# A change to a kernel

A Trainium2 kernel in raw Bass. Each change is traced through the code before it is run; then its result is given, and at the end why.

## The inputs

From the reference program:

~~~python
D_MODEL = 1024
BATCH = 1
SEQ = 512
DEPTH = 2
HEAD_DIM = 64
N_EVEN = (DEPTH + 1) // 2
N_ODD = DEPTH // 2
NORM_EPS = 1e-6
D_FF = ((8 * D_MODEL // 3 + 255) // 256) * 256
POOL_WINDOWS = (2, 4, 8, 16)
POOL_GROUPS = len(POOL_WINDOWS)
POOL_WIDTH = D_MODEL // 4
POOL_GC = POOL_WIDTH // POOL_GROUPS
ATTN_Q_HEADS = (3 * D_MODEL // 4) // HEAD_DIM
ATTN_KV_HEADS = ATTN_Q_HEADS // 3
GQA_GROUP = ATTN_Q_HEADS // ATTN_KV_HEADS
WINDOW = 128
ATTN_BLOCK = 128
ROPE_THETA = 10000.0
EVEN_IN = POOL_WIDTH + (ATTN_Q_HEADS + 2 * ATTN_KV_HEADS) * HEAD_DIM
EVEN_MIX = POOL_WIDTH + ATTN_Q_HEADS * HEAD_DIM
CONV_CH = D_MODEL // 2
CONV_K = 31
SSM_INNER = D_MODEL
SSM_HEAD_DIM = 64
SSM_HEADS = SSM_INNER // SSM_HEAD_DIM
SSM_GROUPS = 4
SSM_STATE = 128
SSM_CONV = 4
SSM_CHUNK = 128
SSM_XBC = SSM_INNER + 2 * SSM_GROUPS * SSM_STATE
ODD_IN = 2 * CONV_CH + SSM_INNER + SSM_XBC + 2 * SSM_HEADS
ODD_MIX = CONV_CH + SSM_INNER
GRID_W = 64
Q_BLOCK = 128
EPS = 1e-6
def setup_inputs(seed=0):
    out = dict(first_inputs(seed))
    for name, value in second_inputs(seed + 1).items():
        if name != "x":
            out[name + "_2"] = value
    return out
def setup_inputs(seed=0):
    import zlib
    import numpy as np
    out = dict(_drawn_inputs(seed))
    spreads = {}
    factors = {'ev_sink': 8.0,
     'cv_ln_b': 4.383,
     'ssm_conv_b': 2.782,
     'q_norm_g_2': 7.412,
     'k_norm_g_2': 7.501,
     'q_a_norm_g_2': 5.779}
    for name, (base, spread) in spreads.items():
        noise = np.random.default_rng([zlib.crc32(name.encode()), seed]).standard_normal(out[name].shape)
        drawn = base * np.exp(spread * noise) if base else spread * noise
        out[name] = jnp.asarray(drawn.astype(out[name].dtype))
    for name, factor in factors.items():
        out[name] = (out[name] * factor).astype(out[name].dtype)
    return out
~~~

## The kernel

This version passes the check below. Parts that the changes do not touch are left out, as marked.

~~~python
from collections import namedtuple
from contextlib import ExitStack
import concourse.bass as bass
import numpy as np
from concourse import mybir
P = 128
S = 512
D = 1024
KD = D // P
F = 2816
NF = F // P
EPS = 1e-6
# ... lines 13 to 25 left out
ACCS = 5
# ... lines 27 to 75 left out
        self.tiles = 0
# ... lines 77 to 87 left out
    def at(self, name):
        return self.marks.get(name, 0)
    def copy(self):
        k = Counts()
        k.blocks, k.tiles, k.hidden, k.sums, k.squares = self.blocks, self.tiles, self.hidden, self.sums, self.squares
# ... lines 93 to 114 left out
        return self.early_tile + j if j < self.skip else self.tile + j - self.skip
class Chain:
    def __init__(self, eng, sem):
        self.eng, self.sem, self.n = eng, sem, 0
    def step(self, ins):
        self.n += 1
        ins.then_inc(self.sem, 1)
        return self.n
    def link(self, ins):
        self.eng.wait_ge(self.sem, self.step(ins))
def build(nc, t, stop=99):
    with ExitStack() as ctx:
        def sb(name, shape, dt=F32):
            return ctx.enter_context(nc.sbuf_tensor(name, shape, dt))
        def sem(name):
            return ctx.enter_context(nc.semaphore(name))
        def over(under, *tensors):
            with ExitStack() as same:
                return [same.enter_context(nc.sbuf_tensor(name, shape, dt)) for name, shape, dt in tensors]
        x = sb("x", [P, KD, S])
        y, = over("xh", ("y", [P, KD, S], F32))
        o_e, = over("xh, xl", ("o_e", [P, WEIGHTS, 640], F32))
        x_hi, = over("xh, xl", ("x_hi", [P, 8, 1024], F32R))
        xh = sb("xh", [P, KD, S], F32R)
        xl = sb("xl", [P, KD, S], F32R)
        w_raw, = over("w_lo", ("w_raw", [P, RING, 1024], F32))
        w_lo = sb("w_lo", [P, RING, 1024], F32R)
        w_hi = sb("w_hi", [P, RING, 1024], F32R)
        ident = sb("ident", [P, P])
        meancol = sb("meancol", [P, 6])
        gains = sb("gains", [P, 20, KD])
        stat = sb("stat", [P, 2, 48])
        red = sb("red", [P, 4, 12])
        tok = sb("tok", [P, 4, 6])
        sb("fill", [P, 48])
        sqsum = sb("sqsum", [P, S])
        tmp = sb("tmp", [P, 2, S])
        g_lo, = over("work", ("g_lo", [P, CONV_T, S], F32R))
        seventh_lo = over("work", ("work_gap", [P, 6, S], F32), ("seventh_lo", [P, 1024], F32R))[1]
        work = sb("work", [P, KD, S])
        sq = work[:, 6:8, :]
        factor = sqsum[:]
        sig, h = work[:, 0:2, :], work[:, 2:6, :]
# ... lines 158 to 164 stand in the diff
            ("e_nsink", [P, 6, 2], F32), ("e_mask", [P, 2, P], BF16), ("e_ident", [P, P], BF16), ("e_fill", [P, 64], BF16),
            ("e_pw", [P, 2, S], F32), ("e_u", [P, 2, S + 16], F32),
            ("e_a", [P, 2, S + 16], F32), ("e_qk", [P, 8, S], F32), ("e_v", [P, 2, S], F32),
            ("m_hi", [P, KD, S], F32R), ("m_lo", [P, KD, S], F32R))
        odd_fixed = [("o_tab", [P, 2 + 2 * P], F32), ("o_small", [P, 234], F32), ("o_a", [32, 2], F32),
                     ("o_r", [32, S], F32), ("o_dt", [P, 4, 32], F32), ("o_nr", [P, 4, 32], F32),
                     ("o_mask", [P, 2, P], BF16), ("identb", [P, P], BF16), ("o_r3", [96, S], BF16), ("o_part", [32, S], BF16),
                     ("o_pick", [96, 32], BF16), ("o_fill", [96, 96], BF16), ("o_x", [P, KD, S], F32), ("o_b", [P, SG, S], F32),
                     ("o_c", [P, SG, S], F32)]
        o_tab, o_small, o_a, o_r, o_dt, o_nr, o_mask, identb, o_r3, o_part, o_pick, _, o_x, o_b, o_c, o_xt, o_z, o_g, o_cv = over(
            "hh", *odd_fixed, ("o_xt", [P, 4, D], F32), ("o_z", [P, KD, S], F32), ("o_g", [P, CONV_T, S], F32),
            ("o_cv", [P, CONV_T, S], F32))
        y_lo, _, z_hi, g_hi = over("hh", *[(n + "_", s, d) for n, s, d in odd_fixed[:-2]], ("y_lo", [P, 2, SG, S], F32R),
                                   ("gap1", [P, 4, D], F32), ("z_hi", [P, KD, S], F32R), ("g_hi", [P, CONV_T, S], F32R))[-4:]
        o_y = over("hh", *[(n + "__", s, d) for n, s, d in odd_fixed], ("gap1_", [P, 4, D], F32), ("o_y", [P, KD, S], F32))[-1]
        o_at, o_bt, o_ct, o_kt = (work[:, 6, q * P:(q + 1) * P] for q in range(4))
        o_ln = work[:, 7, 0:P]
        o_sum, o_product = sqsum[:], tmp[:]
        tab2 = [("b_tab", [P, 4 * S + 2 * P], F32), ("b_small", [P, 64], F32)]
        head2 = [("c_hi", [P, QR + KR, S], F32R), ("c_lo", [P, QR + KR, S], F32R)]
        mid2 = [("b_qk", [P, RAWS, S], F32), ("b_va", [P, S], F32), ("b_partner", [P, 2, S], F32)]
        b_tab, b_small, c_hi, c_lo, b_qk, b_va, b_partner, b_qn, b_qr, b_kn, b_kr, b_vb = over(
            "hh", *tab2, *head2, *mid2, ("b_qn", [P, 4, S], F32), ("b_qr", [P, 2, S], F32), ("b_kn", [P, 4, S], F32),
            ("b_kr", [P, S], F32), ("b_vb", [P, 4, S], F32))
        hi_a = over("hh", ("hi_a", [P, 4, S], F32R))[0]
        hi_b = over("hh", ("b_gap", [P, 4 * S + 2 * P + 64], F32), ("b_gap2", [P, 2 * (QR + KR) * S], F32),
                    ("b_gap3", [P, (RAWS + 3) * S], F32), ("b_gap4", [P, 15 * S], F32), ("hi_b", [P, 5, S], F32R))[-1]
        qk_lo, _, qn_lo, _, kn_lo = over("hh", *[(n + "_l", s, d) for n, s, d in tab2 + head2], ("qk_lo", [P, RAWS, S], F32R),
                                         ("qk_gap", [P, 3 * S], F32), ("qn_lo", [P, 4, S], F32R), ("qr_gap", [P, 2 * S], F32),
                                         ("kn_lo", [P, 4, S], F32R))[4:]
        (ya_hi, ya_lo, b_turned, yb_hi, yb_lo, mm_hi, mm_lo) = over(
            "hh", *[(n + "_", s, d) for n, s, d in tab2], ("ya_hi", [P, 4, S], F32R), ("ya_lo", [P, 4, S], F32R),
            ("b_turned", [P, 2, S], F32), ("yb_hi", [P, 4, S], F32R), ("yb_lo", [P, 4, S], F32R),
            ("mm_hi", [P, KD, S], F32R), ("mm_lo", [P, KD, S], F32R))[2:]
        c_raw = over("hh", *[(n + "__", s, d) for n, s, d in tab2 + head2 + mid2], ("c_raw", [P, QR + KR, S], F32))[-1]
        hidden = [("ph", [P, 8, S], F32R), ("pl", [P, 8, S], F32R), ("sh", [P, 4, 3 * HALF], F32R), ("sl", [P, 4, 3 * HALF], F32R)]
        ph, pl, sh, sl, extra_lo, y_tok = over("hh", *hidden, ("extra_lo", [P, 7, 1024], F32R), ("y_tok", [P, 4, D], F32))
        extra_raw = over("hh", *[(n + "_", s, d) for n, s, d in hidden], ("extra_raw", [P, 7, 1024], F32))[-1]
        hh = sb("hh", [P, NF, S], F32R)
        hl = sb("hl", [P, NF, S], F32R)
        with ExitStack() as same:
            scores = [same.enter_context(nc.psum_tensor(f"scores{i}", [P, 2, S], F32)) for i in range(2)]
# ... lines 207 to 209 left out
        bank = [ctx.enter_context(nc.psum_tensor(f"bank{i}", [P, S], F32)) for i in range(8)]
# ... lines 211 to 214 left out
        blocks_done, acc_drained = sem("blocks_done"), sem("acc_drained")
# ... lines 216 to 221 left out
        dve_step = sem("dve_step")
# ... lines 223 to 231 left out
        side_done, raw_copied, rotated = sem("side_done"), sem("raw_copied"), sem("rotated")
        partner_moved = [sem(f"partner_moved{i}") for i in range(2)]
# ... lines 234 to 266 left out
        def drained(n):
            return ACCS + n + 1
# ... lines 269 to 293 left out
        def round_to(act, n):
            for g in range(rounded[0], min(n, len(widths))):
# ... lines 296 to 302 left out
                act.activation(hi_of(g, whole(g)), src, ACT.Copy).then_inc(w_rounded, 1)
                rounded[0] = g + 1
        def round_piece(act, g, at, width):
# ... lines 306 to 309 left out
            ins = act.activation(hi_of(g, part), raw_of(g, part), ACT.Copy)
            if at + width == widths[g]:
                ins.then_inc(w_rounded, 1)
# ... lines 313 to 315 left out
        def rest_block(pool, g):
# ... lines 317 to 323 left out
            for at in range(0, widths[g], PIECE):
                part = slice(at, min(at + PIECE, widths[g]))
                ins = pool.tensor_tensor(lo_of(g, part), raw_of(g, part), hi_of(g, part).bitcast(F32), ALU.subtract)
            ins.then_inc(w_rest, 1)
        def idle_pe(pe, to, n):
            for _ in range(n):
                pe.matmul(to[:, 0:P], ident[:], ident[:], start=True, stop=True, skip_group_check=True)
# ... lines 331 to 339 left out
        def sum_squares(pe, src, first, mean=0, to=STAT):
            for n in range(4):
                mm = pe.matmul(bank[to][:, n:n + 1], src[:, n * P:(n + 1) * P], meancol[:, mean:mean + 1],
                               start=first and n == 0, stop=True, skip_group_check=True)
            mm.then_inc(squares_summed, 1)
        def spread(pe, c, to=SPREAD):
            pe.wait_ge(rstd_ready, c.norms + 1)
            for n in range(4):
                mm = pe.transpose(bank[to][:, n * P:(n + 1) * P], stat[:, 1, n:n + 1].to_broadcast([P, P]), ident[:])
# ... lines 349 to 383 left out
        def tail_pe(pe, k, e, parts):
            T, g = k.tiles, k.blocks
            for h in range(2):
                pe.wait_ge(acc_drained, acc_free(T + h))
                n = 0
                for b, (hi, lo) in enumerate(parts):
                    if h == 0:
                        pe.wait_ge(w_rest, rest_done(g + b))
                    for q in range(len(hi)):
# ... lines 393 to 396 left out
                        mm = three(pe, bank[(T + h) % ACCS][:, 0:HALF], g + b, q, hi[q][:, half(h)], lo[q][:, half(h)],
# ... lines 398 to 405 left out
        def tail_square_act(act, c, e, h):
            act.wait_ge(*((half_done, e.at("half")) if h == 0 else (blocks_done, block_done(e.blocks - 1))))
            src = bank[(e.tiles - 2 + h) % ACCS][:, 0:HALF]
            act.activation(sq[:, 1, half(h)], src, ACT.Square).then_inc(y_squared, 1)
        def tail_copy_dve(dve, e, h, y):
            src = bank[(e.tiles - 2 + h) % ACCS][:, 0:HALF]
            dve.wait_ge(y_squared, e.at("ysq") - 1 + h)
            dve.tensor_copy(y[:, KD - 1, half(h)], src).then_inc(acc_drained, 1)
        def grow_dve(dve, ch, e, gain, y, low):
# ... lines 415 to 417 left out
            def scaled(i):
# ... lines 419 to 423 left out
                at[i] = ch.step(dve.scalar_tensor_tensor(
                    out=tmp[:, i // 2 % 2, half(i % 2)], in0=y[:, k, half(h)], scalar=gains[:, gain, k:k + 1],
                    in1=bank[SPREAD + h][:, 0:HALF], op0=ALU.mult, op1=ALU.mult))
            scaled(0)
            for i in range(2 * KD):
                h, k = divmod(i, KD)
                dve.wait_ge(dve_step, at[i])
                dve.tensor_tensor(x[:, k, half(h)], x[:, k, half(h)], tmp[:, i // 2 % 2, half(i % 2)], ALU.add)\
# ... lines 432 to 443 left out
        def pre_dve(dve, ch, e, gain, mode, prev):
# ... lines 445 to 461 left out
            for k in range(1, KD):
                ins = dve.tensor_tensor(sqsum[:], work[:, 0, :] if k == 1 else sqsum[:], work[:, k, :], ALU.add)
                if k < KD - 1:
                    ch.link(ins)
                else:
                    ins.then_inc(x_added, 1)
            rstd(dve, c)
            ch.link(dve.tensor_copy(factor, bank[SPREAD][:]))
        def pre_act(act, e, gain, mode, ends=None):
            c, L = e.copy(), e.blocks
# ... lines 472 to 480 left out
            for i in range(2 * KD):
# ... lines 482 to 486 left out
                act.activation(xh[:, k, half(h)], x[:, k, half(h)], ACT.Copy, scale=gains[:, gain, k:k + 1])\
                   .then_inc(xh_ready, 1)
                act.activation(work[:, k, half(h)], x[:, k, half(h)], ACT.Square).then_inc(x_squared, 1)
# ... lines 490 to 501 left out
                if i == (3 if first else 1):
                    round_to(act, L + OPEN)
                if i == KD:
                    round_to(act, L + (FIRST if first else FIRST - 1))
                if i == 2 * KD - 3:
                    round_to(act, L + FIRST)
            round_to(act, L + RING)
            std(act, c, 1)
        def pre_pe(pe, e, mode, opened):
            B, T = e.blocks, e.tiles
# ... lines 512 to 519 left out
            def high(i, tiles):
                h, k = divmod(i, KD)
                for j in tiles:
                    out, cols = bank[(T + j) % ACCS][:, half(h)], slice(k * P, (k + 1) * P)
                    pe.matmul(out, hi_of(B + j, cols), xh[:, k, half(h)], start=k == 0, stop=False)
                    pe.matmul(out, lo_of(B + j, cols), xh[:, k, half(h)], start=False, stop=False)
            def low(i, tiles):
                h, k = divmod(i, KD)
                pe.wait_ge(xl_ready, c.xn + i + 1)
                for j in tiles:
                    out, cols = bank[(T + j) % ACCS][:, half(h)], slice(k * P, (k + 1) * P)
# ... lines 531 to 555 left out
            for j in range(opened, FIRST):
                pe.wait_ge(acc_drained, acc_free(T + j))
                pe.wait_ge(w_rest, rest_done(B + j))
                for k in range(KD):
# ... lines 560 to 564 left out
                    mm = three(pe, bank[(T + j) % ACCS][:], B + j, k, xh[:, k, :], xl[:, k, :], k == 0, k == KD - 1)
# ... lines 566 to 582 left out
        def squares_pool(pool, ch, src, which, ready, done=None):
            for k in which:
# ... lines 585 to 589 left out
                ins = pool.tensor_tensor(sqsum[:], sqsum[:], sq[:, k % 2, :], ALU.add)
                if done is not None and k == which[-1]:
                    ins.then_inc(done, 1)
                else:
                    ch.link(ins)
        def norm_dve(dve, c, src, gain, to):
            dve.wait_ge(spread_ready, c.norms + 1)
            def scaled(k):
                if k >= 2:
                    dve.wait_ge(xl_ready, c.xn + k - 1)
                dve.scalar_tensor_tensor(
                    out=tmp[:, k % 2, :], in0=src[:, k, :], scalar=gain(k),
                    in1=bank[to][:], op0=ALU.mult, op1=ALU.mult).then_inc(xn_ready, 1)
            scaled(0)
            for k in range(KD):
# ... lines 605 to 607 left out
                dve.tensor_tensor(xl[:, k, :], tmp[:, k % 2, :], xh[:, k, :].bitcast(F32), ALU.subtract)\
# ... lines 609 to 625 left out
        def y_dve(dve, c, m, blk):
            dve.wait_ge(blocks_done, block_done(blk))
            dve.tensor_copy(y[:, m, :], bank[(c.tiles + m) % ACCS][:]).then_inc(acc_drained, 1)
# ... lines 629 to 637 left out
        def row_act(act, e, q, g, t):
            n, row = 2 * e.at("tok") + 4 * g, 2 * g + t
            junk = tmp[:].rearrange("p a s -> p (a s)")
# ... lines 641 to 663 left out
        def scale_row_act(act, e, g, t):
# ... lines 665 to 667 left out
            act.activation(y_tok[:, row, cols], y_tok[:, row, cols], ACT.Copy, scale=tok[:, row, 4:5]).then_inc(tok_scaled, 1)
# ... lines 669 to 699 left out
        def parts(kind, c):
            found, at, tile, pair = [], c.blocks, c.tiles, c.hidden // 2
            early = early_tile = skip = 0
            for p, nf in enumerate(PARTS[kind]):
# ... lines 704 to 708 left out
                at, tile, pair = q.down + len(DOWN_BLOCKS), q.out + ACCS, pair + q.pairs
# ... lines 710 to 716 left out
        def mlp_end(c, kind):
            last = parts(kind, c)[-1]
            c.blocks, c.tiles = last.down + len(DOWN_BLOCKS), last.out + ACCS
# ... lines 720 to 730 left out
        def out_bank(q, prod, g):
            n = out_tile(q.final, prod, g)
            return bank[STAT] if n is None else bank[(q.out + n) % ACCS]
# ... lines 734 to 834 left out
        def mlp_act(act, c, e, kind):
# ... lines 836 to 846 left out
            def round_pair(q, j):
# ... lines 848 to 850 left out
                act.activation(ph[:, 2 * j:2 * j + 2, :], h[:, at:at + 2, :], ACT.Copy).then_inc(pair_rounded, 1)
                act.wait_ge(pair_summed, 4 * pair + 4)
                act.activation(sh[:, j, :], s_raw, ACT.Copy).then_inc(pair_rounded, 1)
# ... lines 854 to 893 left out
        def mlp_dve(dve, c, kind):
# ... lines 895 to 908 left out
            def drain(q, prod, g):
                row, half_m = {1: (0, 0), 2: (0, 0), 3: (0, 1), 6: (0, 1), 5: (1, 1), 7: (1, 1), 4: (1, 0)}[prod]
                to = y_tok[:, 2 * g + row, half_m * S:(half_m + 1) * S]
# ... lines 912 to 916 left out
                if (g, row, half_m) in last:
                    dve.wait_ge(*last[g, row, half_m])
                    ins = dve.tensor_tensor(to, to, src, ALU.add)
                else:
                    ins = dve.tensor_copy(to, src)
                last[g, row, half_m] = read_wait(q, prod, g)
                ins.then_inc(last[g, row, half_m][0], 1)
# ... lines 924 to 940 left out
            def drain_up(q, n):
                if kind == "ffn":
# ... lines 943 to 945 left out
                    dve.tensor_tensor(sig[:, hn % 2, :], bank[q.acc(2 * n) % ACCS][:], factor, ALU.mult).then_inc(acc_drained, 1)
# ... lines 947 to 949 left out
                    dve.tensor_tensor(h[:, hn % 4, :], bank[q.acc(2 * n + 1) % ACCS][:], factor, ALU.mult).then_inc(acc_drained, 1)
# ... lines 951 to 953 left out
                else:
                    dve.wait_ge(blocks_done, block_done(q.block(n)))
                    dve.wait_ge(h_ready, hn - 1)
                    dve.scalar_tensor_tensor(out=sig[:, hn % 2, :], in0=bank[q.acc(n) % ACCS][:], scalar=0.0,
# ... lines 958 to 995 left out
        def stream_sp(sp, g, arr, n, at=None, then=None):
# ... lines 997 to 1010 left out
        def project(pe, c, tile, parts):
            pe.wait_ge(acc_drained, acc_free(tile))
            for b, (hi, lo) in enumerate(parts):
                products(pe, bank[tile % ACCS][:], take_block(pe, c), hi, lo, b == 0, b == len(parts) - 1)
# ... lines 1015 to 1029 left out
        def out_dve(dve, ch, c, nblk, g0, y, first=0):
            if first == 0:
                y_begin(dve, ch)
            for m in range(first, KD - 1):
                dve.wait_ge(blocks_done, block_done(g0 + nblk * m + nblk - 1))
                dve.tensor_copy(y[:, m, :], bank[(c.tiles + m) % ACCS][:]).then_inc(acc_drained, 1)
# ... lines 1036 to 1099 left out
        def attend_dve(dve, ch, c, units, turned, early=()):
# ... lines 1101 to 1139 left out
        def attend_act(act, c, units, turned, extra=()):
            n = len(units)
            for s in range(n + BEHIND + 2):
                if 0 <= s - BEHIND < n:
# ... lines 1144 to 1147 left out
                    act.activation(turned[g % 2][:, 0, 0:u["keys"]], bank[TURNED][:, 0:u["keys"]], ACT.Copy)\
                       .then_inc(copied_a, 1)
                if s < n:
# ... lines 1151 to 1157 left out
                    for side in range(2):
                        scale = u["scale"] if u["col"] is None else stat[:, 0, u["col"] + side:u["col"] + side + 1]
                        ins = act.activation(pbuf[:, g % 4, side, 0:u["keys"]], scores[g % 2][:, side, 0:u["keys"]], ACT.Exp,
                                             bias=r[:, 2 + side:3 + side], scale=scale,
                                             accum_out=r[:, 4 + side:5 + side])
                    ins.then_inc(probs_ready, 1)
# ... lines 1164 to 1166 left out
                if 0 <= e < n and units[e]["n"] == 3:
                    u, g, hd = units[e], c.units + e, c.heads + units[e]["head"]
                    act.wait_ge(attended, g + 1)
                    act.activation(u["hi"], bank[HEADS[hd % 2]][:], ACT.Copy).then_inc(head_rounded, 1)
# ... lines 1171 to 1199 left out
        even_turned = [tmp, e_u[:, :, 0:S]]
        e_vt = work[:, 0:2, :]
        def even_sp(sp, c):
            def tables():
                if c.blocks:
                    sp.wait_ge(blocks_done, block_done(c.blocks - 1))
                sp.dma_start(e_tab[:, 0:2432], t["tab_even"]).then_inc(tables_loaded, 16)
# ... lines 1207 to 1210 left out
        def even_end(c):
# ... lines 1212 to 1214 left out
            c.add("raw", 8)
            c.add("rotated", 8)
            attend_end(c, even_units())
            out_end(c)
        def even_pe(pe, c, e):
            k = Counts()
            k.blocks = c.blocks + FIRST
            for n, (kind, i) in list(enumerate(EVEN_TILES))[FIRST:]:
                tile = c.tiles + n
                out = bank[tile % ACCS][:]
                if kind in ("lin", "val"):
                    project(pe, k, tile, [xs_of(xh, xl, KD)])
                elif kind == "turn":
                    pe.wait_ge(acc_drained, acc_free(tile))
                    pe.wait_ge(acc_drained, drained(c.tiles + EVEN_TILES.index(("val", i))))
                    for m in range(4):
                        mm = pe.transpose(out[:, m * P:(m + 1) * P], e_vt[:, i, m * P:(m + 1) * P], ident[:])
                    mm.then_inc(side_done, 1)
                else:
                    pe.wait_ge(acc_drained, acc_free(tile))
                    pe.wait_ge(pooled, i + 1)
                    pe.wait_ge(tables_loaded, 48)
                    pe.matmul(out, e_wg[:, i, :], e_pw[:, i, :], start=True, stop=True).then_inc(side_done, 1)
            pe.wait_ge(acc_drained, drained(c.tiles + len(EVEN_TILES) - 1))
            pe.wait_ge(rotated, 8)
            units = even_units()
            B, T = c.blocks + 12, c.tiles + len(EVEN_TILES)
            def columns_of(ks):
                for q in ks:
                    for m in range(OPEN):
                        mm = three(pe, bank[(T + m) % ACCS][:], B + m, q, m_hi[:, q, :], m_lo[:, q, :],
                                   q == 0, q == KD - 1)
                        if q == KD - 1:
                            mm.then_inc(blocks_done, 1)
            def pooled_part():
                pe.wait_ge(head_split, c.heads + len(units) // 4 - 1)
                pe.wait_ge(pool_split, 2)
                pe.wait_ge(w_rest, rest_done(B + OPEN - 1))
                columns_of((0,))
            attend_pe(pe, c, units, even_turned, {len(units) + BEHIND - 1: pooled_part, len(units) + BEHIND: lambda: columns_of((1,))})
            pe.wait_ge(head_split, c.heads + len(units) // 4 - 1)
            columns_of(range(2, KD - 1))
            pe.wait_ge(head_split, c.heads + len(units) // 4)
            columns_of((KD - 1,))
            k.blocks, k.tiles = B + OPEN, T + OPEN
            out_pe(pe, k, e, [xs_of(m_hi, m_lo, KD)], OPEN)
        def even_act(act, c):
            g = c.blocks
            for n, (kind, i) in enumerate(EVEN_TILES):
                if kind in ("lin", "val"):
                    if n >= FIRST:
                        round_ahead(act, g)
# ... lines 1267 to 1280 stand in the diff
            attend_act(act, c, even_units(), even_turned)
            k = c.copy()
            k.tiles += len(EVEN_TILES)
            out_act(act, k, 1, c.blocks + 12, y)
        def even_dve(dve, ch, c):
            dve.wait_ge(tables_loaded, 48)
            def constants():
                ch.link(dve.tensor_scalar(e_nsink[:].rearrange("p j a -> p (j a)"), e_small[:, 2:14], -1.0, None, ALU.mult))
                ch.link(dve.tensor_copy(e_ident[:], ident[:]))
                ch.link(dve.tensor_copy(e_mask[:, 0, :], e_tab[:, 2 * S:2 * S + P]))
                ch.link(dve.tensor_copy(e_mask[:, 1, :], e_tab[:, 2 * S + 2 * P:2 * S + 3 * P]))
            def tables():
                for q in range(2):
                    ch.link(dve.tensor_tensor(e_tab[:, q * S:(q + 1) * S], e_tab[:, q * S:(q + 1) * S], bank[SPREAD][:], ALU.mult))
            side = c.at("side")
            def pools(i):
                dve.wait_ge(acc_drained, drained(c.tiles + 1))
                u, a, b = e_u[:, i, :], e_a[:, 0, :], e_a[:, 1, :]
                W = S + 16
                ch.link(dve.tensor_tensor(a[:, 1:W], u[:, 0:W - 1], u[:, 1:W], ALU.add))
                rows = slice(HD, P) if i == 0 else slice(0, P)
                ch.link(dve.tensor_tensor(b[rows, 2:W - 1], a[rows, 1:W - 2], a[rows, 3:W], ALU.add))
                if i == 1:
                    ch.link(dve.tensor_tensor(a[:, 4:W - 3], b[:, 2:W - 5], b[:, 6:W - 1], ALU.add))
                    ch.link(dve.tensor_tensor(b[HD:P, 8:W - 8], a[HD:P, 4:W - 12], a[HD:P, 12:W - 4], ALU.add))
                ch.link(dve.tensor_tensor(e_pw[0:HD, i, :], a[0:HD, 8:8 + S], e_tab[0:HD, 1408 + i * S:1408 + (i + 1) * S], ALU.mult))
                ch.link(dve.tensor_tensor(e_pw[HD:P, i, :], b[HD:P, 8:8 + S], e_tab[HD:P, 1408 + i * S:1408 + (i + 1) * S], ALU.mult))
                dve.tensor_tensor(e_pw[:, i, :], e_pw[:, i, :], u[:, 8:8 + S], ALU.subtract).then_inc(pooled, 1)
# ... lines 1309 to 1316 stand in the diff
                    continue
                n = EVEN_TILES.index((kind, i))
                src = bank[(c.tiles + n) % ACCS][:]
                if kind == "lin" and i < 2:
                    dve.wait_ge(blocks_done, block_done(c.blocks + i))
                    dve.tensor_tensor(e_u[:, i, 8:8 + S], src, factor, ALU.mult).then_inc(acc_drained, 1)
                    if i == 1:
                        tables()
                        ch.link(dve.memset(e_u[:, :, 0:8], 0.0))
                        ch.link(dve.memset(e_u[:, :, 8 + S:], 0.0))
                elif kind == "lin":
                    dve.wait_ge(raw_copied, c.at("raw") + i - 1)
                    dve.tensor_tensor(e_qk[:, i - 2, :], src, e_tab[:, 0:S], ALU.mult).then_inc(acc_drained, 1)
                    if i in (5, 7):
                        pools((i - 5) // 2)
                elif kind == "grp":
                    side += 1
                    dve.wait_ge(side_done, side)
                    dve.wait_ge(rotated, turns)
                    dve.tensor_scalar(tmp[:, i, :], src, e_small[:, i:i + 1], None, ALU.mult).then_inc(acc_drained, 1)
                    dve.wait_ge(pool_rounded, i + 1)
                    dve.tensor_tensor(m_lo[:, i, :], tmp[:, i, :], m_hi[:, i, :].bitcast(F32), ALU.subtract)\
                       .then_inc(pool_split, 1)
                    dve.wait_ge(pool_split, i + 1)
                elif kind == "turn":
                    side += 1
                    dve.wait_ge(side_done, side)
                    dve.tensor_copy(e_v[:, i, :], src).then_inc(acc_drained, 1)
                else:
                    dve.wait_ge(blocks_done, block_done(c.blocks + 10 + i))
                    dve.tensor_tensor(e_vt[:, i, :], src, factor, ALU.mult).then_inc(acc_drained, 1)
                    if i == 0:
                        constants()
            dve.wait_ge(acc_drained, drained(c.tiles + len(EVEN_TILES) - 1))
            dve.wait_ge(rotated, 8)
            attend_dve(dve, ch, c, even_units(), even_turned)
            k = c.copy()
            k.tiles += len(EVEN_TILES)
            out_dve(dve, ch, k, 1, c.blocks + 12, y)
        SIGN, BACK, MASK_F, MASK_B = 0, 1, 2, 2 + P
        CW, CB_, LG, LB, SW, SB, DS, NG, DTB, ALOG = 0, 124, 128, 132, 136, 200, 216, 224, 232, 233
        LAST = 2 * CONV_T + 25
# ... lines 1359 to 1371 left out
        DWC = 5
# ... lines 1373 to 1382 left out
        def odd_pool(pool, c):
# ... lines 1384 to 1423 left out
            for i in range(CONV_T):
                pool.tensor_tensor(o_cv[:, i, :], o_cv[:, i, :], tmp[:, 0, :], ALU.subtract).then_inc(centered, 1)
# ... lines 1426 to 1429 left out
            for i in range(CONV_T):
                pool.tensor_tensor(o_cv[:, i, :], o_cv[:, i, :], tmp[:, 1, :], ALU.mult).then_inc(normed, 1)
# ... lines 1432 to 1455 left out
        def scan_banks(T):
            free = [(T + i) % ACCS for i in range(ACCS)]
            return free[0:2], (free[2], free[4]), ((5, 6), (7, free[3]))
        def odd_pe(pe, c, e):
            k = c.copy()
            k.blocks += FIRST
            rows = work[0:32, 2, :]
            for at, (kind, n) in enumerate(ORDER_ODD):
                tile = c.tiles + at
                out = bank[tile % ACCS]
# ... lines 1466 to 1485 left out
            T = c.tiles + len(ORDER_ODD)
# ... lines 1487 to 1554 left out
            B = c.blocks + ODD_LINS
            first = [bank[(T + m) % ACCS][:] for m in range(2)]
# ... lines 1557 to 1583 left out
            for q in range(CONV_T + KD):
# ... lines 1585 to 1587 left out
                mm = three(pe, bank[(T + 2) % ACCS][:], B + 4 + b, at, hi[q], lo[q], q == 0, q == CONV_T + KD - 1)
# ... lines 1589 to 1591 left out
        def odd_act(act, c):
            act.wait_ge(odd_loaded, 32)
            act.activation(o_a[:, 0:1], o_small[0:32, ALOG:ALOG + 1], ACT.Exp).then_inc(a_ready, 1)
            B, T = c.blocks, c.tiles
            def product(q):
                if q >= 2:
                    act.wait_ge(conv_tap, q)
                act.activation(o_product[:, q % 2, :], o_g[:, 3, :], ACT.Copy, scale=tap_weight(3, TAPS[q + 1]))\
                   .then_inc(conv_product, 1)
            for at, (kind, n) in enumerate(ORDER_ODD):
                if kind == "turn":
                    half, q = divmod(n, 4)
                    act.wait_ge(turns_done, n + 1)
                    act.activation(o_xt[:, q, half * S:(half + 1) * S], bank[(T + at) % ACCS][:], ACT.Copy).then_inc(x_turned, 1)
                if kind != "lin":
                    continue
                tile = bank[(T + at) % ACCS][:]
                i = n - XBCS[0]
                if n in XBCS:
                    act.wait_ge(xbc_drained, i + 1)
                    act.activation(tile, work[:, 2 + i % 2, :], ACT.Identity, bias=o_small[:, SB + i:SB + i + 1],
# ... lines 1613 to 1620 left out
                if n in GLUS and GLUS.index(n) % 2 == 1:
                    i = GLUS.index(n) // 2
                    act.wait_ge(acc_drained, drained(T + at))
                    act.activation(work[:, i % 2, :], work[:, i % 2, :], ACT.Sigmoid).then_inc(glu_done, 1)
# ... lines 1625 to 1644 left out
            def round_y(j):
                act.wait_ge(gated, j + 1)
                act.activation(z_hi[:, j, :], o_x[:, j, :], ACT.Copy, scale=o_small[:, NG + j:NG + j + 1]).then_inc(y_rounded, 1)
            def gate_g(i):
# ... lines 1649 to 1651 left out
                act.activation(tmp[:, i % 2, :], o_cv[:, i, :], ACT.Silu, bias=o_small[:, LB + i:LB + i + 1],
                               scale=o_small[:, LG + i:LG + i + 1]).then_inc(g_silu, 1)
                act.wait_ge(g_silu, i + 1)
                act.activation(g_hi[:, i, :], tmp[:, i % 2, :], ACT.Copy).then_inc(g_rounded, 1)
            act.activation(red[:, 0, 11:12], meancol[:, 0:1], ACT.Exp)
            for i in range(CONV_T - 1):
                act.wait_ge(conv_made, i + 1)
                act.activation(o_cv[:, i, :], bank[DWC + i][:], ACT.Copy).then_inc(conv_copied, 1)
# ... lines 1660 to 1683 left out
            for j in range(KD):
                act.wait_ge(xn_ready, c.at("xnr") + j + 1)
                act.activation(xh[:, j, :], tmp[:, j % 2, :], ACT.Copy).then_inc(xh_ready, 1)
# ... lines 1687 to 1692 left out
        def odd_dve(dve, ch, c):
            B, T = c.blocks, c.tiles
# ... lines 1695 to 1704 left out
            def tap():
# ... lines 1706 to 1710 left out
                ins = conv(dve, i, j, bank[DWC + i][:])
                if j == TAPS[-1]:
                    ins.then_inc(conv_made, 1)
                else:
                    last[i] = ch.step(ins)
            A, Bq, C, Dq = (work[0:32, q, :] for q in (2, 3, 4, 5))
            side = c.at("side")
            for at, (kind, n) in enumerate(ORDER_ODD):
                src = bank[(T + at) % ACCS]
# ... lines 1720 to 1756 left out
                if n in GLUS:
                    i, gate = divmod(GLUS.index(n), 2)
                    dst = work[:, i % 2, :] if gate else o_g[:, i, :]
                    dve.tensor_tensor(dst, src[:], factor, ALU.mult).then_inc(acc_drained, 1)
                    if gate:
                        dve.wait_ge(glu_done, i + 1)
                        ins = dve.tensor_tensor(o_g[:, i, :], o_g[:, i, :], work[:, i % 2, :], ALU.mult)
                        if i < CONV_T - 1:
                            ch.link(ins)
                        else:
                            ins.then_inc(g_made, 1)
# ... lines 1768 to 1770 left out
                if n in XBCS:
# ... lines 1772 to 1778 left out
                    src = work[:, 2 + i % 2, :]
# ... lines 1780 to 1783 left out
                    for j, (a, b, d) in ((0, (2, S, -2)), (1, (1, S, -1)), (3, (0, S - 1, 1))):
# ... lines 1785 to 1787 left out
                        ins = dve.scalar_tensor_tensor(out=o[:, a:b], in0=src[:, a + d:b + d], scalar=w(j), in1=o[:, a:b],
                                                       op0=ALU.mult, op1=ALU.add)
                        if j < 3:
                            at = ch.step(ins)
                        else:
                            ins.then_inc(xbc_convolved, 1)
# ... lines 1794 to 1825 left out
            for s in range(1, n + LAG + 2, 2):
                if s == 4 * MEAN_K - 1:
                    dve.wait_ge(mean_ready, 1)
                    dve.tensor_copy(tmp[:, 0, :], bank[cb[MEAN_K % 2]][:]).then_inc(norm_copied, 1)
                elif s == 4 * SPREAD_K - 1:
                    dve.wait_ge(spread_ready, c.norms + 1)
                    dve.tensor_copy(tmp[:, 1, :], bank[cb[SPREAD_K % 2]][:]).then_inc(norm_copied, 1)
                if s < n:
# ... lines 1834 to 1838 left out
                    for part, cols in ((slice(0, wide), slice(st * P, S)), (slice(wide, 640), slice(0, (st + 1) * P))):
                        e, size = both[:, :, part], part.stop - part.start
                        ins = dve.tensor_tensor(e, e, bank[cb[u % 2]][:, cols].unsqueeze(1).broadcast_to([P, 2, size]), ALU.mult)
                    ins.then_inc(weighted, 1)
# ... lines 1843 to 1850 left out
            def split_g(i):
                dve.wait_ge(g_rounded, i + 1)
                dve.tensor_tensor(g_lo[:, i, :], tmp[:, i % 2, :], g_hi[:, i, :].bitcast(F32), ALU.subtract).then_inc(g_split, 1)
# ... lines 1854 to 1869 left out
            for m in range(2):
                ch.link(dve.tensor_copy(tmp[:, m, :], bank[STAT][:]))
                ch.link(dve.tensor_tensor(tmp[:, m, :], tmp[:, m, :], bank[(T2 + m) % ACCS][:], ALU.mult))
                dve.tensor_tensor(o_y[:, m, :], tmp[:, m, :], bank[7 - m][:], ALU.add).then_inc(acc_drained, 1)
# ... lines 1874 to 1891 left out
        def moves(layer, r):
            def pieces(item):
                return 4 if item[0] == "rot" else 8
            return 16 * (layer * sum(map(pieces, ROTS2[r % 2::2])) + sum(map(pieces, ROTS2[r % 2:r + 1:2])))
# ... lines 1896 to 1901 left out
        LATENTS = [(b_qn, qn_lo, 0, hi_b[:, 0, :]), (b_kn, kn_lo, 0, hi_b[:, 1, :]), (b_qn, qn_lo, 1, hi_b[:, 2, :]), (b_kn, kn_lo, 1, hi_b[:, 3, :]),
# ... lines 1903 to 1928 left out
        mix2_turned = [tmp, b_turned]
# ... lines 1930 to 1944 left out
        def mix2_end(c):
# ... lines 1946 to 1948 left out
            c.add("rotated", len(ROTS2))
# ... lines 1950 to 1961 left out
        def b_sq(q):
            return work[:, 3 + q % 5, :]
        b_vt = work[:, 1, :]
# ... lines 1965 to 1971 left out
        def mix2_pe(pe, c, e):
# ... lines 1973 to 1993 left out
            for kind, i in ORDER2:
# ... lines 1995 to 2000 left out
                out = bank[tile % ACCS][:]
# ... lines 2002 to 2048 left out
            pe.wait_ge(rotated, c.at("rotated") + len(ROTS2))
# ... lines 2050 to 2063 left out
            late = k.tiles % ACCS in HEADS
            def gate():
                if k.tiles % ACCS in HEADS:
# ... lines 2067 to 2071 left out
            for m in range(KD):
# ... lines 2073 to 2077 left out
                for q, (hi, lo) in enumerate(((ya_hi, ya_lo), (yb_hi, yb_lo))):
                    pe.wait_ge(acc_drained, acc_free(k.tiles))
                    out = bank[k.tiles % ACCS][:]
# ... lines 2081 to 2093 left out
            for q in range(2):
                pe.wait_ge(acc_drained, acc_free(k.tiles + q))
                slots.append(take_block(pe, k))
                for j in range(KD - 1):
                    three(pe, bank[(k.tiles + q) % ACCS][:], slots[q], j, mm_hi[:, j, :], mm_lo[:, j, :], j == 0, False)
            pe.wait_ge(merged_split, KD * (c.at("tables") + 1))
            for q in range(2):
                three(pe, bank[(k.tiles + q) % ACCS][:], slots[q], KD - 1, mm_hi[:, KD - 1, :], mm_lo[:, KD - 1, :], False, True)\
# ... lines 2102 to 2104 left out
        def round_grouped(act, i):
            act.activation(GROUPED_HI[i], b_qk[:, i, :], ACT.Copy).then_inc(grouped_rounded, 1)
        def mix2_act(act, c, layer):
            g = c.blocks
            T = c.tiles
            n = -1
            def move(r):
# ... lines 2112 to 2114 left out
                if r >= 2:
                    act.wait_ge(rotated, c.at("rotated") + r - 1)
                for to in range(0, P, wide):
                    at = to + wide if to // wide % 2 == 0 else to - wide
                    act.dma_start(b_partner[to:to + wide, r % 2, :], src[at:at + wide, :]).then_inc(partner_moved[r % 2], 16)
            for kind, i in ORDER2:
# ... lines 2121 to 2126 left out
                if (kind, i) == ("upn", 1):
                    act.wait_ge(rotated, c.at("rotated") + ROTS2.index(("rot", 3)) + 1)
                    round_grouped(act, 4)
                    round_grouped(act, 0)
                if (kind, i) == ("kn", 1):
                    act.wait_ge(rotated, c.at("rotated") + len(ROTS2))
# ... lines 2133 to 2147 left out
                elif kind == "spread" and i >= RAWS:
                    for q in range(QR if i == RAWS else KR):
# ... lines 2150 to 2154 left out
                        act.activation(c_hi[:, j, :], tmp[:, j % 2, :], ACT.Copy).then_inc(xh_ready, 1)
            k = c.copy()
            def round_latent(j):
                src, _, at, to = LATENTS[j]
                act.activation(to, src[:, at, :], ACT.Copy).then_inc(latent_rounded, 1)
# ... lines 2160 to 2166 left out
            for m in range(KD):
                for q in range(2):
# ... lines 2169 to 2171 left out
                    act.activation(work[:, q, :], work[:, q, :], ACT.Sigmoid,
# ... lines 2173 to 2176 left out
                act.activation(mm_hi[:, m, :], work[:, 2, :], ACT.Copy).then_inc(merged_rounded, 1)
            k.tiles = T + 4 * KD
            out_act(act, k, 1, g, y)
        def mix2_pool(pool, c):
            L = c.at("tables")
            def split_grouped(i):
                if i == 1:
                    pool.wait_ge(grouped_split, SPLITS * L + 2)
                pool.wait_ge(grouped_rounded, SPLITS * L + i + 2)
                pool.tensor_tensor(qk_lo[:, i, :], b_qk[:, i, :], GROUPED_HI[i].bitcast(F32), ALU.subtract)\
                    .then_inc(grouped_split, 1)
            def split_latent(j):
                src, lo, at, hi = LATENTS[j]
                pool.wait_ge(latent_rounded, len(LATENTS) * L + j + 1)
                pool.tensor_tensor(lo[:, at, :], src[:, at, :], hi.bitcast(F32), ALU.subtract).then_inc(latent_split, 1)
            extra = {at + 2: (lambda j=j: split_latent(j)) for j, at in enumerate(LATENT_AT)}
            extra.update({at: (lambda i=at + 1: split_grouped(i)) for at in range(3)})
            attend_pool(pool, c, grouped_units() + latent_units(), extra)
        def mix2_dve(dve, ch, c):
            T, B, L = c.tiles, c.blocks, c.at("tables")
            side, rots = c.at("side"), c.at("rotated")
            dve.wait_ge(tables_loaded, 48 + 32 * (L + 1))
            xn = c.xn
            n, lins = -1, 0
            for kind, i in ORDER2:
                if kind == "add":
                    first, many = (0, QR) if i == CQ else (QR, KR)
                    dve.wait_ge(x_squared, c.at("sq") + first + many)
                    for q in range(first + 1, first + many):
                        ins = dve.tensor_tensor(b_sq(first), b_sq(first), b_sq(q), ALU.add)
                        if q < first + many - 1:
                            ch.link(ins)
                    ins.then_inc(c_added, 1)
                if kind == "sum":
                    if i in ROOTS2:
                        dve.wait_ge(std_ready, c.at("std") + 1 + list(ROOTS2).index(i))
                        dve.reciprocal(stat[:, 0, ROOTS2[i]], stat[:, 0, ROOTS2[i]]).then_inc(rstd2_ready, 1)
                    if i == GQ + 3:
                        dve.wait_ge(rstd2_ready, c.at("rstd2") + 2)
                        ch.link(dve.tensor_scalar(stat[:, 1, 8:40], stat[:, 0, 0:32], -HD ** -0.5, None, ALU.mult))
                        ch.link(dve.tensor_scalar(stat[:, 0, 0:32], stat[:, 0, 0:32], HD ** -0.5, None, ALU.mult))
                if kind in ("rot", "rotkr", "rotup"):
# ... lines 2219 to 2225 stand in the diff
                        ch.link(dve.scalar_tensor_tensor(out=work[:, 0, :], in0=b_partner[:, r % 2, :], scalar=b_small[:, 7:8],
                                                         in1=b_tab[:, SIN_A:SIN_A + S], op0=ALU.mult, op1=ALU.mult))
                        dve.wait_ge(x_squared, c.at("sq") + NORMS2.index(("qk", i)) + 1)
                        ch.link(dve.scalar_tensor_tensor(out=dst, in0=dst, scalar=b_small[:, 0:1],
                                                         in1=b_tab[:, COS_A:COS_A + S], op0=ALU.mult, op1=ALU.mult))
                    else:
                        ch.link(dve.tensor_tensor(work[:, 0, :], b_partner[:, r % 2, :], b_tab[:, sin:sin + S], ALU.mult))
                        ch.link(dve.tensor_tensor(dst, dst, b_tab[:, cos:cos + S], ALU.mult))
                    dve.tensor_tensor(dst, dst, work[:, 0, :], ALU.add).then_inc(rotated, 1)
                if kind in STEPS2:
                    continue
                n += 1
                src = bank[(T + n) % ACCS]
                if (kind, i) in LINS2:
                    dve.wait_ge(blocks_done, block_done(B + lins))
                    lins += 1
                if kind == "qk":
                    dve.tensor_tensor(b_qk[:, i, :], src[:], factor, ALU.mult).then_inc(acc_drained, 1)
                elif kind in ("cq", "kv"):
                    dve.tensor_tensor(c_raw[:, i if kind == "cq" else QR + i, :], src[:], factor, ALU.mult)\
                       .then_inc(acc_drained, 1)
                elif kind == "kr":
                    dve.tensor_tensor(b_kr[:], src[:], factor, ALU.mult).then_inc(acc_drained, 1)
                elif kind == "va":
                    dve.tensor_tensor(b_vt, src[:], factor, ALU.mult).then_inc(acc_drained, 1)
                elif kind == "turn":
                    side += 1
                    dve.wait_ge(side_done, side)
                    dve.tensor_copy(b_va[:], src[:]).then_inc(acc_drained, 1)
                elif kind == "spread" and i < RAWS:
                    side += 1
                    dve.wait_ge(side_done, side)
                    dve.scalar_tensor_tensor(out=b_qk[:, i, :], in0=b_qk[:, i, :], scalar=b_small[:, 1:2], in1=src[:],
                                             op0=ALU.mult, op1=ALU.mult).then_inc(acc_drained, 1)
                elif kind == "spread":
                    side += 1
                    dve.wait_ge(side_done, side)
                    many = QR if i == RAWS else KR
                    for q in range(many):
                        j = q if i == RAWS else QR + q
                        if j >= 2:
                            dve.wait_ge(xl_ready, xn + j - 1)
                        dve.scalar_tensor_tensor(out=tmp[:, j % 2, :], in0=c_raw[:, j, :], scalar=b_small[:, 2 + j:3 + j],
# ... lines 2269 to 2271 left out
                        dve.tensor_tensor(c_lo[:, j, :], tmp[:, j % 2, :], c_hi[:, j, :].bitcast(F32), ALU.subtract)\
                           .then_inc(xl_ready, 1)
                    dve.wait_ge(xl_ready, xn + j + 1)
                elif kind in ("upr", "upn"):
# ... lines 2276 to 2278 left out
                    else:
                        dve.wait_ge(up_done, 6 * L + u // 2 + 1)
                    dve.tensor_copy(b_qr[:, i, :] if kind == "upr" else b_qn[:, i, :], src[:]).then_inc(acc_drained, 1)
                elif kind == "kn":
                    if i == 3:
                        dve.wait_ge(blocks_done, block_done(B + len(LINS2) + 3))
                    else:
                        dve.wait_ge(up_done, 6 * L + 3 + i + 1)
                    dve.tensor_copy(b_kn[:, i, :], src[:]).then_inc(acc_drained, 1)
                    if i < 2:
                        j = (4, 0)[i]
                        dve.wait_ge(grouped_rounded, SPLITS * L + i + 1)
# ... lines 2291 to 2293 left out
            def values(first):
                for i in (first, first + 1):
                    dve.wait_ge(*((blocks_done, block_done(B + len(LINS2) + 4)) if i == 3 else (vb_done, 3 * L + i + 1)))
# ... lines 2297 to 2300 left out
            G, g = KD * L, B + len(LINS2) + 5
            for m in range(KD):
                for q in range(2):
                    dve.wait_ge(blocks_done, block_done(g + 3 * m + q))
                    dve.tensor_tensor(work[:, q, :], bank[(T + 4 * m + q) % ACCS][:], factor, ALU.mult).then_inc(acc_drained, 1)
# ... lines 2306 to 2309 left out
                dve.tensor_tensor(work[:, 2, :], work[:, 0, :], bank[(T + 4 * m + 2) % ACCS][:], ALU.mult).then_inc(acc_drained, 1)
                dve.tensor_tensor(work[:, 3, :], work[:, 1, :], bank[(T + 4 * m + 3) % ACCS][:], ALU.mult).then_inc(acc_drained, 1)
                dve.wait_ge(acc_drained, drained(T + 4 * m + 3))
                dve.tensor_tensor(work[:, 2, :], work[:, 2, :], work[:, 3, :], ALU.add).then_inc(merged, 1)
                dve.wait_ge(merged_rounded, G + m + 1)
                dve.tensor_tensor(mm_lo[:, m, :], work[:, 2, :], mm_hi[:, m, :].bitcast(F32), ALU.subtract)\
# ... lines 2316 to 2475 left out
        def _(dve):
            c = Counts()
            ch = Chain(dve, dve_step)
            dve.sem_inc(acc_drained, ACCS)
# ... lines 2480 to 2489 left out
            for at in (0, S):
                ins = dve.tensor_tensor(w_lo[:, 1, at:at + S], w_raw[:, 1, at:at + S], w_hi[:, 1, at:at + S].bitcast(F32), ALU.subtract)
            ins.then_inc(second_rest, 1)
# ... lines 2493 to 2548 left out
def lay_out(a):
# ... lines 2550 to 2596 left out
    ins, ups, kvs, gates, outs, smalls, fup, fdown = ([] for _ in range(8))
    for i in range(2):
        w = a["w_in_2"][i]
        kr = np.tile(w[:, 1408 + order_b], (1, 4))
        ins.append(tiles_of(np.concatenate([w[:, 768:1408], w[:, k_cols], w[:, q_cols], kr, w[:, 640:768]], 1)))
# ... lines 2602 to 2617 left out
    for name, parts in (("b_in", ins), ("b_up", ups), ("b_kv", kvs), ("b_gates", gates), ("b_out", outs),
# ... lines 2619 to 2632 left out
~~~

## The check

Each version is built for the chip and then run in the instruction-level simulator with its race detector on. The run must end, and the outputs must be finite and agree with the reference within bounds. A version can fail by a data race, a semaphore race, a deadlock, NaN or inf, wrong values, a read of memory that it has not written, or a refusal by the build. The simulator fills memory that was never written with NaN and refuses most reads of bytes that still belong to an earlier tile.

## Change 1, to the kernel above

~~~diff
--- before.py
+++ after.py
@@ -158,7 +158,7 @@
         s_raw = tmp[:].rearrange("p a s -> p (a s)")[:, 0:3 * HALF]
         seventh_raw = work[:, 6:8, :].rearrange("p a s -> p (a s)")
         pbuf = work[:].rearrange("p (g a) s -> p g a s", a=2)
-        raw, partner = work[:, 2:6, :], work[:, 6:8, :]
+        partner = work[:, 2:6, :]
         BF16 = mybir.dt.bfloat16
         e_tab, e_wg, e_small, e_nsink, e_mask, e_ident, _, e_pw, e_u, e_a, e_qk, e_v, m_hi, m_lo = over(
             "hh", ("e_tab", [P, 2560], F32), ("e_wg", [P, 2, P], F32), ("e_small", [P, 14], F32),
@@ -1267,14 +1267,11 @@
                     g += 1
                 if kind == "lin" and i >= 2:
                     act.wait_ge(blocks_done, block_done(g - 1))
-                    act.activation(raw[:, i % 4, :], bank[(c.tiles + n) % ACCS][:], ACT.Copy).then_inc(raw_copied, 1)
-                    act.wait_ge(raw_copied, c.at("raw") + i - 1)
-                    if i >= 4:
-                        act.wait_ge(rotated, i - 3)
                     for to in range(4):
                         at = to + 1 - 2 * (to % 2)
-                        act.dma_start(partner[32 * to:32 * to + 32, i % 2, :], raw[32 * at:32 * at + 32, i % 4, :])\
-                           .then_inc(partner_moved[i % 2], 16)
+                        ins = act.activation(partner[32 * to:32 * to + 32, i % 4, :],
+                                             bank[(c.tiles + n) % ACCS][32 * at:32 * at + 32, :], ACT.Copy)
+                    ins.then_inc(raw_copied, 1)
                 if kind == "grp":
                     act.wait_ge(acc_drained, drained(c.tiles + n))
                     act.activation(m_hi[:, i, :], tmp[:, i, :], ACT.Copy).then_inc(pool_rounded, 1)
@@ -1309,8 +1306,8 @@
             turns = 0
             for kind, i in EVEN_ORDER:
                 if kind == "rot":
-                    dve.wait_ge(partner_moved[i % 2], 64 * (i // 2))
-                    ch.link(dve.tensor_tensor(tmp[:, i % 2, :], partner[:, i % 2, :], e_tab[:, S:2 * S], ALU.mult))
+                    dve.wait_ge(raw_copied, c.at("raw") + i - 1)
+                    ch.link(dve.tensor_tensor(tmp[:, i % 2, :], partner[:, i % 4, :], e_tab[:, S:2 * S], ALU.mult))
                     dve.tensor_tensor(e_qk[:, i - 2, :], e_qk[:, i - 2, :], tmp[:, i % 2, :], ALU.add)\
                        .then_inc(rotated, 1)
                     turns += 1
@@ -2219,7 +2216,7 @@
                     r = ROTS2.index((kind, i))
                     dst, _ = rotated_tile(kind, i)
                     cos, sin = (COS_A, SIN_A) if kind == "rot" else (COS_B, SIN_B)
-                    dve.wait_ge(partner_moved[r % 2], 256 + moves(L, r))
+                    dve.wait_ge(partner_moved[r % 2], moves(L, r))
                     dve.wait_ge(rotated, rots)
                     rots += 1
                     if kind == "rot" and i < 4:
~~~

### Trace

1. The diff, in order.
 - Tile names: `raw` (work[:, 2:6]) and the two-slot `partner` (work[:, 6:8]) become one four-slot `partner = work[:, 2:6, :]`.
 - `even_act`: for each `lin` with i >= 2, one full PSUM copy, a wait on `raw_copied`, a wait `rotated >= i - 3` (i >= 4) and four DMAs become four 32-partition ScalarE copies from the PSUM bank into `partner[.., i % 4]`. The last one raises `raw_copied`.
 - `even_dve`: `rot` waits on `raw_copied` instead of `partner_moved`, and reads slot `i % 4`.
 - `mix2_dve`: the base 256 leaves the `partner_moved` threshold.

2. Is the new activation legal? The input is PSUM partitions 32*at to 32*at+31, the output SBUF partitions 32*to to 32*to+31. For to = 0..3, at = 1, 0, 3, 2. Each operand has dim 0 stepping one row, 32 partitions, a start at a quadrant boundary, and its own start address. ScalarE reads PSUM and writes fp32 to SBUF. The two sides have equal shapes, [32, 512]. The Trainium skill says that an operand's partitions come from dim 0 of its own access pattern, which this keeps. Nothing printed refuses it.

3. Does `raw_copied` still cover all four pieces? Only `to = 3` carries the increment. The Trainium skill describes ScalarE's queue as strict FIFO, and the four pieces are consecutive activations on that one engine. For i = 2 the count reaches base + 1, and both DVE waits ask for `c.at("raw") + i - 1` = base + 1. For i = 9 both sides give base + 8, matching `c.add("raw", 8)`. DVE reads the bank in `lin` only after that wait, so ScalarE and VectorE do not meet in the bank here. The counts agree.

4. Does the 256 removal fit? Formerly the even part used i = 2..9: four per parity, four DMAs each, 16 each, so 4 * 4 * 16 = 256 per semaphore. With N_EVEN = 1 this happened once. Those DMAs are gone, so the base is 0 and `moves(L, r)` stands alone. The increment in `mix2_act` is unchanged. The threshold is consistent.

5. Which waits went with the removed block? The wait on `raw_copied` guarded the DMA source and has no remaining reader. The wait `rotated >= i - 3` guarded reuse of the partner slot: at i = 4 it asked for one rotation, so rot 2 was finished before slot 0 was refilled. Now slot reuse has distance four: slots for i = 2..9 are 2, 3, 0, 1, 2, 3, 0, 1. The first reuse is i = 6 over slot 2, which rot 2 reads; the last is i = 9 over slot 1, which rot 5 reads. For each, rot i-4 must have read before ScalarE writes.

6. Does any other line order rot 2's read before the write at i = 6? ScalarE's only printed wait in that branch is `act.wait_ge(blocks_done, block_done(g - 1))`, completion of lin 6's products by TensorE. TensorE, in `project`, waits `acc_drained >= acc_free(tile)`. With `drained(n)` = ACCS + n + 1 = n + 6 and an initial `dve.sem_inc(acc_drained, ACCS)`, a five-bank ring frees a tile when the tile five earlier is drained. The `lin` blocks are numbered 0 to 9 and the `val` blocks 10 and 11, so lin 6 is tile 6 when no `grp` stands before it. It then needs tile 1, lin 1, drained. That drain is `dve.tensor_tensor(e_u[:, i, 8:8 + S], ...)`, before `tables()` even runs.

7. Could the left-out tile order tighten this? `EVEN_TILES` is not printed. grp 0 needs `pools(0)`, called after DVE's lin 5; grp 1 needs `pools(1)`, after lin 7; a turn needs a `val`, whose block follows all the lins. At most one extra tile can therefore precede lin 6, making it tile 7, which needs tile 2, lin 2, drained. But rot 2 adds into `e_qk[:, 0, :]`, which lin 2's drain writes, so rot 2 comes after that drain in DVE order. Even the tighter case leaves rot 2's partner read after the event that TensorE awaits.

8. Could another chain carry it? `round_ahead(act, g)` has an unseen body; it serves weight rounding, and the visible weight machinery counts `w_rounded`, `w_rest` and `blocks_done`, none raised by `rot`. The DVE read is confirmed by `ch.link`, which raises `dve_step`; ScalarE does not wait on that here. The rotation's own signal is `rotated`, whose printed waiters in the even part are TensorE before attention and DVE itself, both too late for i = 6. No printed edge runs from rot 2 to the refill.

9. Run the bad schedule. ScalarE copies i = 2, 3, 4, 5 into slots 2, 3, 0, 1, each needing only its block. DVE drains lin 1, then runs `tables()` and the two memsets, or is merely delayed. TensorE finishes tile 5 after tile 0 is drained and tile 6 after tile 1 is drained. ScalarE then writes slot 2 with lin 6 while DVE has not performed `tensor_tensor(tmp[:, 0, :], partner[:, 2, :], ...)` for rot 2. That is a write after read across two engines with nothing ordering it. At i = 7, lin 7 as tile 7 needs lin 2 drained while slot 3 belongs to rot 3, so the same gap recurs. In the usual timing DVE may be ahead, which would leave values right, but the order is not enforced.

10. Remaining places. The region work[:, 2:6] is the one `raw` wrote first, at the same point and after the same wait, so first use gains no new hazard. `tmp[:, i % 2]` is reused by rot i + 2 on the same DVE after rot i's add; rot i + 1's linked product stands in between. This is a same-engine write after read, and the wait linked to that product covers rot i's add. All 128 partitions of each slot are written before use, so no unwritten read arises.

11. Weighing. Legality, counts and the 256 base close. What stays open is the slot reuse at i = 6 and 7, where the removed `rotated` wait was the only visible order between DVE's read of `partner` and ScalarE's refill. The ring of five accumulators is too loose by at least one tile to replace it. With a race detector on, the expected first failure is an unordered SBUF access between ScalarE and VectorE on work[:, 2:6], whether or not the values come out right. The unseen body of `round_ahead` is the main doubt.

Verdict before the run: it fails with a data race (chance of passing: 14 in 100).

### Result

The version failed with a data race.

~~~text
RaceCondition: Single-core race (core 0)
WRITE(work) without proper synchronization with prior op READ(work) which is DVE instruction #313, but this WRITE is only synchronized with DVE instructions through #305.
Prior Instruction I-29052 : DVE TensorTensor wait:S[raw_copied]>=1 out=[dt.float32@tmp_set:[[1024, 128], [1, 512]]] in=[dt.float32@work_set+2048:[[4096, 128], [1, 512]], dt.float32@e_tab_set+512:[[2560, 128], [1, 512]]] op=AluOpType.mult  update:S[dve_step]++1
Current Instruction I-24078 : ACT Activation wait:S[blocks_done]>=93 out=[dt.float32@work_set+2048:[[4096, 32], [1, 512]]] in=[dt.float32@bank0_set+16384:[[512, 32], [1, 512]], 0, 1, 0] func=ActivationFunctionType.Copy 
~~~

## Trying a fix

Steps 5 and 9 found this fault. DVE #313, waiting `raw_copied` >= 1, is rot 2 reading work_set+2048, slot 2 of `partner`. ScalarE's 32-partition copy into that slot, known ordered only through DVE #305, is the first piece for i = 6. A wait on `rotated` at distance four is missing.

~~~diff
--- before.py
+++ after.py
@@ -1268,4 +1268,6 @@
                 if kind == "lin" and i >= 2:
                     act.wait_ge(blocks_done, block_done(g - 1))
+                    if i >= 6:
+                        act.wait_ge(rotated, i - 5)
                     for to in range(4):
                         at = to + 1 - 2 * (to % 2)
~~~

For i = 6 to 9 the wait asks for 1 to 4 rotations, so rots 2 to 5 have read their slots before the refill. The new risk is a deadlock. The kernel before the change already held the copy for lin i + 1 until `rotated` reached i - 3, one lin earlier than this wait, so DVE's order should allow it. The order of rotations rests on the left-out `EVEN_ORDER`, likely ascending. A hidden second fault is the remaining doubt. Chance of passing: 90 in 100.

The patched version passed the check.

The pass confirms that `rotated >= i - 5` closes the race and that no deadlock follows under this check; the patched version was not run on a chip. The patch cures the fault: `rotated` is raised by the add linked behind each slot's read. It holds ScalarE back until that add is done, a little longer than the read alone needs, and keeps the change. The ascending order of the rotations was a guess at the left-out `EVEN_ORDER`, marked likely.

## Why change 1 failed

When a slot's last reader and its next writer are on different engines, the writer must be ordered after the reader, by a wait of its own or through other waits. The rule comes from the code and the message; the Trainium skill calls engines independent and unsynced access a real hazard. Before the change `act.wait_ge(rotated, i - 3)`, at reuse distance two, ordered each refill of `partner` behind the rotation that had read the slot; `blocks_done` says nothing of the slot's reader. On a chip a late rot 2 could multiply lin 6's data (not run).

The trace in hindsight. Right cause; steps 5, 6 and 8 decided it: reuse at distance four, and only `blocks_done` behind the refill.

Step 7 overlooked a wait where it says that the tighter case "leaves rot 2's partner read after the event that TensorE awaits". With a `grp` tile before lin 6, TensorE would also meet `pe.wait_ge(pooled, i + 1)`, raised at the end of `pools(0)` after lin 5 on DVE, which could come after rot 2. That case rested on the left-out `EVEN_TILES` and `EVEN_ORDER`; the message settles it, since the order stopped short of rot 2's read.

The doubt over the left-out body of `round_ahead` is settled too: it added no order that reaches that read. The patched version passed with the removed base of 256 untouched, as step 4 recounted.

To carry over. When a change removes a wait, or alters which engine fills a buffer or how many slots it has, trace each slot's next writer back to its last reader. More slots lengthen the reuse distance, but each reuse still needs some order from the reader to the writer. A removed wait needs a replacement only where no other order does its work; the removed wait on `raw_copied` needed none.
